# A change to a kernel

A Trainium2 kernel in raw Bass. Each change is traced through the code before it is run; then its result is given, and at the end why.

## The inputs

From the reference program:

~~~python
D_MODEL = 1024
BATCH = 1
SEQ = 2048
DEPTH = 2
CHUNK = 64
N_MIXERS = 2
N_ATTN_LAYERS = (DEPTH + 1) // 2
N_RNN_LAYERS = DEPTH // 2
ATTN_HEADS = 16
ATTN_HEAD_DIM = D_MODEL // ATTN_HEADS
ATTN_WIDTH = ATTN_HEADS * ATTN_HEAD_DIM
Q_BLOCK = 128
RNN_WIDTH = D_MODEL
RNN_BLOCK_WIDTH = 256
RNN_BLOCKS = RNN_WIDTH // RNN_BLOCK_WIDTH
CONV_WIDTH = 4
LRU_C = 8.0
DEEPNORM_ALPHA = (2.0 * DEPTH) ** 0.25
DEEPNORM_BETA = (8.0 * DEPTH) ** -0.25
LN_EPS = 1e-5
kernel_name = "fox_rglru_deepnorm_hybrid"
_drawn_inputs = setup_inputs
def setup_inputs(seed: int = 0) -> dict:
    key = jax.random.key(seed)
    ks = jax.random.split(key, 16)
    nA, nR = N_ATTN_LAYERS, N_RNN_LAYERS
    f32 = jnp.float32
    x = jax.random.normal(ks[0], (BATCH, SEQ, D_MODEL), f32)
    ln_g = 1.0 + 0.02 * jax.random.normal(ks[1], (DEPTH, D_MODEL), f32)
    ln_b = 0.02 * jax.random.normal(ks[2], (DEPTH, D_MODEL), f32)
    attn_w_in = jax.random.normal(ks[3], (nA, D_MODEL, 4 * ATTN_WIDTH + ATTN_HEADS), f32) * D_MODEL ** -0.5
    attn_b_f = jax.random.uniform(ks[4], (nA, ATTN_HEADS), f32, 1.0, 4.0)
    attn_w_out = jax.random.normal(ks[5], (nA, ATTN_WIDTH, D_MODEL), f32) * (ATTN_WIDTH ** -0.5 * DEEPNORM_BETA)
    rnn_w_in = jax.random.normal(ks[6], (nR, D_MODEL, 2 * RNN_WIDTH), f32) * D_MODEL ** -0.5
    rnn_conv_w = jax.random.normal(ks[7], (nR, CONV_WIDTH, RNN_WIDTH), f32) * CONV_WIDTH ** -0.5
    rnn_conv_b = 0.02 * jax.random.normal(ks[8], (nR, RNN_WIDTH), f32)
    rnn_w_a = jax.random.normal(ks[9], (nR, RNN_BLOCKS, RNN_BLOCK_WIDTH, RNN_BLOCK_WIDTH), f32) * RNN_BLOCK_WIDTH ** -0.5
    rnn_b_a = 0.02 * jax.random.normal(ks[10], (nR, RNN_WIDTH), f32)
    rnn_w_i = jax.random.normal(ks[11], (nR, RNN_BLOCKS, RNN_BLOCK_WIDTH, RNN_BLOCK_WIDTH), f32) * RNN_BLOCK_WIDTH ** -0.5
    rnn_b_i = 0.02 * jax.random.normal(ks[12], (nR, RNN_WIDTH), f32)
    a0 = jax.random.uniform(ks[13], (nR, RNN_WIDTH), f32, 0.9, 0.999)
    rnn_lambda = jnp.log(a0) - jnp.log1p(-a0)
    rnn_w_out = jax.random.normal(ks[14], (nR, RNN_WIDTH, D_MODEL), f32) * (RNN_WIDTH ** -0.5 * DEEPNORM_BETA)
    return {
        "x": x, "ln_g": ln_g, "ln_b": ln_b,
        "attn_w_in": attn_w_in, "attn_b_f": attn_b_f, "attn_w_out": attn_w_out,
        "rnn_w_in": rnn_w_in, "rnn_conv_w": rnn_conv_w, "rnn_conv_b": rnn_conv_b,
        "rnn_w_a": rnn_w_a, "rnn_b_a": rnn_b_a, "rnn_w_i": rnn_w_i, "rnn_b_i": rnn_b_i,
        "rnn_lambda": rnn_lambda, "rnn_w_out": rnn_w_out,
    }
def setup_inputs(seed=0):
    import zlib
    import numpy as np
    out = dict(_drawn_inputs(seed))
    spreads = {}
    factors = {'rnn_conv_b': 5.87, 'rnn_b_a': 64.0, 'rnn_b_i': 55.859}
    for name, (base, spread) in spreads.items():
        noise = np.random.default_rng([zlib.crc32(name.encode()), seed]).standard_normal(out[name].shape)
        drawn = base * np.exp(spread * noise) if base else spread * noise
        out[name] = __import__('jax').numpy.asarray(drawn.astype(out[name].dtype))
    for name, factor in factors.items():
        out[name] = (out[name] * factor).astype(out[name].dtype)
    return out
~~~

## The kernel

This version passes the check below. Parts that the changes do not touch are left out, as marked.

~~~python
import itertools
from contextlib import ExitStack
import concourse.bass as bass
from concourse import mybir
P = 128
BANK = 512
ALU = mybir.AluOpType
ACT = mybir.ActivationFunctionType
F32 = mybir.dt.float32
F32R = mybir.dt.float32r
BF16 = mybir.dt.bfloat16
AX_X = mybir.AxisListType.X
HEADS = 16
HEAD_DIM = 64
# ... lines 15 to 32 left out
def project(nc, stage, x, w, groups, gate_bias=None, cum=None):
# ... lines 34 to 38 left out
    S, D = x.shape
# ... lines 40 to 63 left out
    with ExitStack() as ctx:
# ... lines 65 to 110 left out
        def sync(sp, behind):
# ... lines 112 to 125 left out
            def store(t):
# ... lines 127 to 136 left out
                elif kind == "rows":
# ... lines 138 to 313 left out
        def vector(dve, behind):
# ... lines 315 to 331 left out
            def take_low(t):
# ... lines 333 to 339 left out
                if scale != 1.0:
                    nc.vector.scalar_tensor_tensor(out=lo, in0=source(kind, s), scalar=scale, in1=raw(hi),
                                                   op0=ALU.mult, op1=ALU.subtract).then_inc(evac_l, 1)
# ... lines 343 to 351 left out
            def forget_sums(n):
# ... lines 353 to 355 left out
                if n:
                    nc.vector.tensor_copy(last[:, 0:1], fcum[:, BANK - 1:BANK]).then_inc(f_dve, 1)
                else:
                    nc.vector.memset(last[:, 0:1], 0.0).then_inc(f_dve, 1)
                dve.wait_ge(f_dve, 6 * n + 3)
                nc.vector.tensor_tensor_scan(fcum, fe, fo, last[:, 0:1], ALU.add, ALU.add).then_inc(f_scan, 1)
                dve.wait_ge(f_scan, n + 1)
                nc.vector.tensor_copy(f_out[n][0].bitcast(F32R), fcum).then_inc(f_dve, 1)
                nc.vector.tensor_scalar(f_out[n][2].bitcast(F32R), fcum, -1.0, None, ALU.mult).then_inc(f_dve, 1)
                dve.wait_ge(f_dve, 6 * n + 5)
                nc.vector.tensor_tensor(f_out[n][1], fcum, f_out[n][0], ALU.subtract).then_inc(f_dve, 1)
                dve.wait_ge(f_dve, 6 * n + 6)
                nc.vector.tensor_scalar(f_out[n][3], f_out[n][1], -1.0, None, ALU.mult).then_inc(f_dve, 1)
            for t in range(4):
                low(t)
            split(0, 1, 1)
            for c in range(NS):
                for b in range(4):
                    if b == 3 and c + 1 < NS:
                        low(4 * c + 7)
                    take_low(4 * c + b)
                    if b < 3 and c + 1 < NS:
                        low(4 * c + 4 + b)
                    if c == 0 and b < MT:
                        split(1, b, 2)
                    if c == 2 and b == 3:
                        split_forget()
                    if c + 1 == NS and b == 1:
                        split(2, None, 3)
            nc.vector.memset(fo, 0.0).then_inc(f_dve, 1)
            for strip in range(2, LAST):
                if strip + 1 < LAST:
                    split(strip + 1, None, (strip + 1) // 2 + 2)
                for q in range(TILES):
                    take_low(strip * TILES + q)
                    if strip == 2 and q % 2 == 0:
                        forget_sums(q // 2)
                behind(strip)
        HELD["project"] = {
            "programs": (sync, gpsimd, tensor, scalar, vector), "last": LAST - 1,
            "products": lambda e: e.wait_ge(products, LAST * TILES),
            "out": lambda e: e.wait_ge(evac_h, LAST * TILES),
            "strip": lambda e, strip: e.wait_ge(products, tile_done(strip)),
            "weights": lambda e: e.wait_ge(w_split, piece(LAST - 1)),
            "stored": lambda e, strips: [e.wait_ge(stored[s], 16 * strips * TILES // RING) for s in range(RING)],
            "forget": lambda e: (e.wait_ge(f_stored, 64 * NS), e.wait_ge(f_prod, NS)),
            "summed": lambda e: (e.wait_ge(f_dve, 6 * NS + 1), e.wait_ge(f_scan, NS)),
        }
def wait(engine, sem, value):
    if not isinstance(value, int) or value > 0:
        engine.wait_ge(sem, value)
def alternate(m, n, lag=0):
    return sorted([(0, j) for j in range(m)] + [(1, j) for j in range(n)], key=lambda x: (x[1] + lag * x[0], x[0]))
def attend(nc, stage, qs, ks, vs, gs, cum, ys):
    pa, ident = HELD.pop("project"), HELD["ident"]
    pa_sync, pa_gpsimd, pa_tensor, pa_scalar, pa_vector = pa["programs"]
    S = qs.shape[2]
    D = qs.shape[1]
    QT = S // P
    GT = QT // 2
    GW = 2 * P
    STEPS = 2 * QT
    GROUPS = 2 * GT
    PAIRS = D // HEAD_DIM // 2
    PB = BANK // P
    n_chunks = [(s % QT) // PB + 1 for s in range(STEPS)]
    first = [sum(n_chunks[:s]) for s in range(STEPS)]
    CH = sum(n_chunks)
    ROWS = 4
    TURN_LAG = 3
    SKIP = 3
    SB, TB = 2, 4
    HG = GT // 2
    LAG = 4
    AR = LAG + 2
    ALL = GROUPS * PAIRS
    assert CH % SB == 0 and CH % TB == 0 and GROUPS % 4 == 0
    def chunks_before(it, s):
        return it * CH + first[s] if s >= 0 else it * CH - CH + first[s + STEPS]
    def width(s, j):
# ... lines 436 to 442 stand in the diff
    LOWS = CH - SPLITS
    assert S == 4 * BANK and ROWS == PB
    def lows_before(it, c):
        return it * LOWS + c - splits_in[c] if c >= 0 else (it - 1) * LOWS + c + CH - splits_in[c + CH]
    with ExitStack() as ctx:
        a = Alloc(nc, ctx, stage)
        q1, q2, k1, k2, val, probs, ph, pl = ({} for _ in range(8))
        def rows(t, name, k, dt=F32R):
            t[k] = a.sb(f"{name}{k}", [P, S], dt)
        def values(k):
            val[k] = a.sb(f"val{k}", [P, QT, P], F32R)
        def turned_rows(t, name, k):
            t[k] = a.sb(f"{name}{k}", [P, QT, GW], F32R)
        rows(q1, "q1_", 0)
        rows(q2, "q2_", 0)
        rows(k1, "k1_", 0)
        rows(probs, "probs", 0, F32)
        rows(k1, "k1_", 1)
        rows(k2, "k2_", 1)
        turned_rows(ph, "ph", 0)
        rows(q1, "q1_", 1)
        rows(q2, "q2_", 1)
        turned_rows(pl, "pl", 0)
        values(1)
        rows(probs, "probs", 1, F32)
        rows(k2, "k2_", 0)
        values(0)
        turned_rows(ph, "ph", 1)
        turned_rows(pl, "pl", 1)
        for k in range(2, ROWS):
            rows(probs, "probs", k, F32)
        gate = a.sb("gate", [HEAD_DIM, 4, GW])
        low_sum = a.sb("low_sum", [HEAD_DIM, 2, GW])
        scale = a.sb("scale", [HEAD_DIM, 2, HG, GW])
        att = a.sb("att", [HEAD_DIM, AR, GW])
        y = a.sb("y", [HEAD_DIM, GW])
        yh = a.sb("yh", [HEAD_DIM, 2, GW], F32R)
        yl = a.sb("yl", [HEAD_DIM, 2, GW], F32R)
        rden_rows = a.sb("rden_rows", [2 * HG, 2, P])
        copied = a.sb("copied", [P, PB, P])
        a.sb("free", [P, P])
        mask = a.sb("mask", [P, BANK])
        least = a.sb("least", [P, ROWS, PB])
        den = a.sb("den", [P, 2, 2 * HG])
        rden = a.sb("rden", [P, 2, 2 * HG])
        sps = [a.ps(f"sps{i}", [P, BANK]) for i in range(SB)]
        tps = [a.ps(f"tps{i}", [P, PB, P]) for i in range(TB)]
        ops = [a.ps(f"ops{i}", [P, 2, GW]) for i in range(2)]
        inverse_sums = nc.dram_tensor("inverse_sums", (2, HG * GW), F32, kind="Internal").ap()
        def result(n):
            if n < ALL - LAG:
                return yh[:, n % 2, :], yl[:, n % 2, :]
            return scale[:, n // HG % 2, n % HG, :].bitcast(F32R), gate[:, n % 4, :].bitcast(F32R)
        waited = a.sem("waited")
        const_ready = a.sem("const_ready")
        ones_ready = [a.sem(f"ones_ready{i}") for i in range(2)]
        head_loaded = [a.sem(f"head_loaded{i}") for i in range(2)]
        val_loaded = [a.sem(f"val_loaded{i}") for i in range(2)]
        first_rows = [a.sem(f"first_rows{i}") for i in range(S // BANK)]
        first_val = [a.sem(f"first_val{i}") for i in range(S // BANK)]
        gate_loaded = [a.sem(f"gate_loaded{i}") for i in range(4)]
        y_stored = [a.sem(f"y_stored{i}") for i in range(2)]
        scored = a.sem("scored")
        scores_out = a.sem("scores_out")
        probs_ready = a.sem("probs_ready")
        turned = a.sem("turned")
        high_out = a.sem("high_out")
        low_out = a.sem("low_out")
        split_high = a.sem("split_high")
        split_out = a.sem("split_out")
        weighed = a.sem("weighed")
        rden_ready = a.sem("rden_ready")
        rden_turned = a.sem("rden_turned")
        rden_out = a.sem("rden_out")
        rden_stored = a.sem("rden_stored")
        scale_loaded = [a.sem(f"scale_loaded{i}") for i in range(2)]
        moved = a.sem("moved")
        summed = a.sem("summed")
        scaled = a.sem("scaled")
        gated = a.sem("gated")
        y_ready = a.sem("y_ready")
        def beside_row(s, j):
            return j == 0 and s % QT < 3 * PB
# ... lines 526 to 533 left out
        def sync(sp, behind):
# ... lines 535 to 554 left out
                    sp.dma_start(raw(val[0][:, c * PB:(c + 1) * PB, :]),
                                 vs[at, 0:1, :].rearrange("(t p) h e -> p t (h e)", p=P)).then_inc(first_val[c], 16)
            def load_head(it, hp):
                h = 2 * it + hp
                rows = head_rows(h)
                one = bass.ds(h, 1) if not isinstance(h, int) else slice(h, h + 1)
                wait(sp, scored, chunks_before(it, QT * (hp + 1)) - CH if hp == 0 else it * CH)
                wait(sp, weighed, it * GROUPS - GT if hp == 0 else it * GROUPS)
                sp.sem_inc(waited, 1)
                lo, hi = slice(0, HEAD_DIM), slice(HEAD_DIM, P)
                A = HEAD_DIM
                for n, (dst, src) in enumerate(((q1[hp][lo, :], qs[0, rows, :]), (q1[hp][hi, :], qs[0, rows, :]),
                                 (k1[hp][lo, :], ks[0, rows, :]), (k1[hp][hi, :], ks[1, rows, :]),
                                 (q2[hp][lo, :], qs[1, rows, :]), (k2[hp][lo, :], ks[0, rows, :]),
                                 (q2[hp][A + 2:A + 4, :], cum[2:4, one, :].rearrange("k h s -> (k h) s")),
                                 (k2[hp][A:A + 2, :], cum[0:2, one, :].rearrange("k h s -> (k h) s")))):
                    if n == 6 and hp and isinstance(it, int) and it == 0:
                        sp.wait_ge(ones_ready[1], 2)
                    sp.dma_start(raw(dst), src).then_inc(head_loaded[hp], 16)
                sp.dma_start(raw(val[hp][:, :, :]), vs[:, one, :].rearrange("(t p) h e -> p t (h e)", p=P))\
                    .then_inc(val_loaded[hp], 16)
            def load_gate(n):
                h, c = n // GT, n % GT * GW
                wait(sp, gated, 2 * (n - 3))
                sp.dma_start(gate[:, n % 4, :], gs[head_rows(h), c:c + GW]).then_inc(gate_loaded[n % 4], 16)
            def store_rden(f):
                sp.wait_ge(rden_out, f + 1)
                sp.dma_start(inverse_sums[f % 2].rearrange("(e p) -> e p", p=P), rden_rows[:, f % 2, :])\
                    .then_inc(rden_stored, 16)
            def load_scale(f):
                wait(sp, gated, 2 * HG * (f - 1))
                sp.wait_ge(rden_stored, 16 * (f + 1))
                sp.dma_start(scale[:, f % 2, :, :].rearrange("p g s -> p (g s)"),
                             inverse_sums[f % 2].partition_broadcast(HEAD_DIM)).then_inc(scale_loaded[f % 2], 16)
            def store_y(n):
                h, c = n // GT, n % GT * GW
                sp.wait_ge(y_ready, n + 1)
                for l, t in enumerate(result(n)):
                    sp.dma_start(ys[l, head_rows(h), c:c + GW], raw(t)).then_inc(y_stored[n % 2], 16)
            pa_sync(sp, lambda q: load_first_head(q) if q < S // BANK else None)
            pa["products"](sp)
            load_gate(0)
            load_gate(1)
            load_head(0, 1)
            pa["stored"](sp, pa["last"] + 1)
            for n in range(ALL):
                if n + 2 < ALL - LAG + 2:
                    load_gate(n + 2)
                if n == 0:
                    store_rden(0)
                    load_scale(0)
                if n % HG == HG - 2 and n + 2 < ALL:
                    store_rden(n // HG + 1)
                if n % HG == HG - 1 and n + 1 < ALL:
                    load_scale(n // HG + 1)
                store_y(n)
                if n == ALL - LAG - 1:
                    for m in range(ALL - LAG + 2, ALL):
                        load_gate(m)
                behind(n)
                ahead = n + LAG + 1
                if ahead % GROUPS == 0 and ahead < ALL:
                    load_head(ahead // GROUPS, 1)
                if ahead % GROUPS == GT and ahead // GROUPS + 1 < PAIRS:
                    load_head(ahead // GROUPS + 1, 0)
        def gpsimd(pool):
            pa_gpsimd(pool)
            pa["summed"](pool)
            nc.gpsimd.memset(mask[:, :], 0.0).then_inc(const_ready, 1)
            pool.wait_ge(const_ready, 1)
            nc.gpsimd.affine_select(out=mask[:, BANK - P:], in_=mask[:, BANK - P:], compare_op=ALU.is_ge, fill=MASKED,
                                    base=0, pattern=[[-1, P]], channel_multiplier=1).then_inc(const_ready, 1)
            pa["products"](pool)
            pool.wait_ge(const_ready, 2)
            nc.gpsimd.memset(raw(q2[1][HEAD_DIM:HEAD_DIM + 4, :]), 1.0).then_inc(ones_ready[1], 1)
            pool.wait_ge(ones_ready[1], 1)
            nc.gpsimd.memset(raw(k2[1][HEAD_DIM:HEAD_DIM + 4, :]), 1.0).then_inc(ones_ready[1], 1)
            pool.wait_ge(ones_ready[1], 2)
            pa["stored"](pool, pa["last"] + 1)
            def add_halves(n):
# ... lines 635 to 653 stand in the diff
                c, n = first[s] + j, width(s, j) // P
                at = (slice(None), slice(j * PB, j * PB + n), slice(i % 2 * P, (i % 2 + 1) * P))
                pool.wait_ge(high_out, it * CH + c + 1)
                nc.gpsimd.tensor_copy(ph[g % 2][at], copy_of(s, j)).then_inc(split_high, 1)
# ... lines 658 to 664 stand in the diff
                        if on_pool(s, j):
                            split(it, s, j)
                n = (k - TURN_LAG - 3) // 2
# ... lines 668 to 674 stand in the diff
                hp, i = s // QT, s % QT
                if isinstance(it, int) and it == 0 and hp == 0:
                    if i % PB == 0 and j == 0:
                        pe.wait_ge(first_rows[i // PB], 128)
                elif i == 0 and j == 0:
                    wait(pe, head_loaded[hp], 128 * (it + hp))
                c = first[s] + j
                w = width(s, j)
                out = sps[c % SB][:, 0:w]
                wait(pe, scores_out, it * CH + c - SB + 1)
                keys = slice(j * BANK, j * BANK + w)
                K = HEAD_DIM + 4
                nc.tensor.matmul(out, q1[hp][:, i * P:(i + 1) * P], k1[hp][:, keys], start=True, stop=False)
                nc.tensor.matmul(out, q2[hp][0:K, i * P:(i + 1) * P], k2[hp][0:K, keys], start=False, stop=True)\
                    .then_inc(scored, 1)
            def turn(it, s, j):
                if j == 0:
                    wait(pe, probs_ready, it * STEPS + s + 1)
                c = first[s] + j
                past = chunks[c - TB]
                if on_pool(*past):
                    wait(pe, high_out, it * CH + c - TB + 1)
                else:
                    wait(pe, low_out, lows_before(it, c - TB) + 1)
                if it == 0 and c == 0:
                    pa["out"](pe)
                for k in range(width(s, j) // P):
                    t0 = (j * PB + k) * P
                    mm = nc.tensor.transpose(tps[c % TB][:, k, :], probs[s % ROWS][:, t0:t0 + P], ident[:, :])
                mm.then_inc(turned, 1)
            def weigh(it, g, lo, hi):
                hp, gh, b = g // GT, g % GT, g % 2
                KT = 2 * gh + 2
                if lo == 0:
                    if isinstance(it, int) and it == 0 and hp == 0:
                        if gh % 2 == 0:
                            pe.wait_ge(first_val[gh // 2], 16)
                    elif gh == 0:
                        wait(pe, val_loaded[hp], 16 * (it + hp))
                    c = first[2 * g + 1] + n_chunks[2 * g + 1]
                    wait(pe, low_out, it * LOWS + c - splits_in[c])
                    wait(pe, split_out, it * SPLITS + splits_in[c])
                    wait(pe, moved, 2 * (it * GROUPS + g - 1))
                    if g % HG == 0:
                        wait(pe, rden_out, (it * GROUPS + g) // HG)
                for kt in range(lo, hi):
                    c0 = P if kt == KT - 1 else 0
                    for t in (ph, pl):
                        mm = nc.tensor.matmul(ops[b][:, 0, c0:GW], val[hp][:, kt, :], t[b][:, kt, c0:GW],
                                              start=(kt == 0 and t is ph), stop=(kt == KT - 1 and t is pl))
                if hi == KT:
                    mm.then_inc(weighed, 1)
                    if g % HG == HG - 2:
                        f = (it * GROUPS + g) // HG
                        wait(pe, rden_ready, f + 1)
                        nc.tensor.transpose(ops[b][0:2 * HG, 1, 0:P], rden[:, f % 2, :], ident[:, :]).then_inc(rden_turned, 1)
            def step(it, s, begun):
                t_it, t_s = (it, s - TURN_LAG) if s >= TURN_LAG else (it - 1, s - TURN_LAG + STEPS)
                g = (s - TURN_LAG - 2) // 2
                w_it, w_g = (it, g) if g >= 0 else (it - 1, g + GROUPS)
                turning = (s >= TURN_LAG or begun) and t_s < STEPS
                weighing = (g >= 0 or begun) and w_g < GROUPS
                KT = 2 * (w_g % GT) + 2
                lo, hi = (0, KT // 2) if (s - TURN_LAG) % 2 == 0 else (KT // 2, KT)
                scoring = s < STEPS
                scores_now = n_chunks[s] if scoring else 0
                parts = max(scores_now + (n_chunks[t_s] if turning else 0), 1)
                turns = n_chunks[t_s] if turning else 0
                order = alternate(scores_now, turns, -1)
                for j in range(parts):
                    if order and order[j][0]:
                        turn(t_it, t_s, order[j][1])
                    elif order:
                        score(it, s, order[j][1])
                    if weighing:
                        k0, k1_ = (lo + (hi - lo) * max(j + d - SKIP, 0) // max(parts - SKIP, 1) for d in range(2))
                        if j + 1 == parts:
                            k1_ = hi
                        if k1_ > k0:
                            weigh(w_it, w_g, k0, k1_)
            for s in range(STEPS):
                step(0, s, False)
            for it in range(1, PAIRS):
                for s in range(STEPS):
                    step(it, s, True)
            for s in range(STEPS, STEPS + 2 + TURN_LAG):
                step(PAIRS - 1, s, True)
        def scalar(act, beside):
            pa_scalar(act)
            pa["products"](act)
            def exps(it, s):
                i, g = s % QT, s // 2
                w = (i + 1) * P
                wait(act, scores_out, it * CH + first[s] + n_chunks[s])
                f = (it * GROUPS + g) // HG
                wait(act, rden_ready, f - 1)
                nc.scalar.activation(probs[s % ROWS][:, 0:w], probs[s % ROWS][:, 0:w], ACT.Exp,
                                     bias=least[:, s % ROWS, n_chunks[s] - 1:n_chunks[s]], scale=-1.0,
                                     accum_out=den[:, f % 2, s % (2 * HG):s % (2 * HG) + 1]).then_inc(probs_ready, 1)
            def high(it, s, j):
                i, g = s % QT, s // 2
# ... lines 776 to 786 left out
            def move(it, g):
# ... lines 788 to 791 left out
                if n % HG == HG - 2:
                    f = n // HG
                    act.wait_ge(rden_turned, f + 1)
                    wait(act, rden_stored, 16 * (f - 1))
                    nc.scalar.activation(rden_rows[:, f % 2, :], ops[b][0:2 * HG, 1, 0:P], ACT.Copy).then_inc(rden_out, 1)
                wait(act, summed, n - 1)
                wait(act, gated, 2 * (n - AR + 1))
                nc.scalar.activation(att[:, n % AR, :], ops[b][0:HEAD_DIM, 0, :], ACT.Copy).then_inc(moved, 1)
                nc.scalar.activation(low_sum[:, b, :], ops[b][HEAD_DIM:P, 0, :], ACT.Copy).then_inc(moved, 1)
            def step(it, s, begun):
                def at(d, run):
# ... lines 803 to 805 left out
                    elif n < 0 and begun:
                        run(it - 1, n + STEPS)
                at(TURN_LAG, lambda t, n: [high(t, n, j) for j in range(n_chunks[n])])
                at(1, exps)
                if (s - TURN_LAG) % 2 == 0:
                    at(TURN_LAG + 3, lambda t, n: move(t, n // 2))
            for s in range(STEPS):
                step(0, s, False)
            for it in range(1, PAIRS):
                for s in range(STEPS):
                    step(it, s, True)
                    if it == PAIRS - 1:
                        beside(s)
            for s in range(STEPS, STEPS + 3 + TURN_LAG):
                step(PAIRS - 1, s, False)
        def vector(dve, beside):
# ... lines 822 to 830 left out
            def take(it, s, j):
# ... lines 832 to 844 left out
                else:
                    nc.vector.tensor_scalar(out, scores, 1.0, before, ALU.mult, ALU.min, accum_out=found)\
                        .then_inc(scores_out, 1)
            def low(it, s, j):
                i, g = s % QT, s // 2
# ... lines 850 to 854 left out
            def invert(it, g):
                f = (it * GROUPS + g) // HG
                if g % HG == HG - 1:
# ... lines 858 to 860 left out
            def finish(n):
                f = n // HG
                dve.wait_ge(y_ready, n)
                dve.wait_ge(gate_loaded[n % 4], 16 * (n // 4 + 1))
                dve.wait_ge(scale_loaded[f % 2], 16 * (f // 2 + 1))
                nc.vector.tensor_tensor(gate[:, n % 4, :], scale[:, f % 2, n % HG, :], gate[:, n % 4, :], ALU.mult)\
                    .then_inc(scaled, 1)
                dve.wait_ge(scaled, n + 1)
                dve.wait_ge(summed, n + 1)
                high_, low_ = result(n)
                nc.vector.tensor_tensor(high_, att[:, n % AR, :], gate[:, n % 4, :], ALU.mult).then_inc(gated, 1)
                nc.vector.tensor_tensor(y[:, :], att[:, n % AR, :], gate[:, n % 4, :], ALU.mult).then_inc(gated, 1)
                dve.wait_ge(gated, 2 * n + 2)
                nc.vector.tensor_tensor(low_, y[:, :], raw(high_), ALU.subtract).then_inc(y_ready, 1)
            def step(it, s, begun):
                def at(d, run):
# ... lines 877 to 879 left out
                    elif n < 0 and begun:
                        run(it - 1, n + STEPS)
                t_it, t_s = (it, s - TURN_LAG) if s >= TURN_LAG else (it - 1, s - TURN_LAG + STEPS)
                turning = (s >= TURN_LAG or begun) and t_s < STEPS
# ... lines 884 to 896 left out
            for it in range(1, PAIRS):
                for s in range(STEPS):
                    step(it, s, True)
                    if it == PAIRS - 1:
                        beside(s)
            for s in range(STEPS, STEPS + 3 + TURN_LAG):
                step(PAIRS - 1, s, False)
            for n in range(ALL - LAG, ALL):
                finish(n)
        HELD["attend"] = {
            "programs": (sync, gpsimd, tensor, scalar, vector),
            "scored": lambda e: e.wait_ge(scored, (PAIRS - 1) * CH + first[QT]),
            "last_scored": lambda e: e.wait_ge(scored, PAIRS * CH),
            "weighed": lambda e, n: e.wait_ge(weighed, n),
            "turned": lambda e: e.wait_ge(turned, PAIRS * CH),
            "scores_out": lambda e: e.wait_ge(scores_out, PAIRS * CH),
            "low_out": lambda e: (e.wait_ge(low_out, PAIRS * LOWS), e.wait_ge(split_out, PAIRS * SPLITS)),
            "moved": lambda e: (e.wait_ge(moved, 2 * ALL), e.wait_ge(rden_out, ALL // HG)),
# ... lines 915 to 919 left out
def recur(nc, stage, us, gs, conv_w, conv_b, w_a, b_a, w_i, b_i, lam, w_out, x1, ln_g, ln_b, out):
# ... lines 921 to 925 left out
    S, D = x1.shape
# ... lines 927 to 930 left out
    CT = 2
    STEPS = BLOCKS * NC
# ... lines 933 to 983 left out
    with ExitStack() as ctx:
# ... lines 985 to 1010 left out
        gate = a.sb("gate", [P, CT, BANK])
# ... lines 1012 to 1025 left out
        yl, yh = a_.bitcast(F32R), q_.bitcast(F32R)
# ... lines 1027 to 1090 left out
        gated = a.sem("gated")
# ... lines 1092 to 1104 left out
        def _(sp):
# ... lines 1106 to 1152 left out
            def load_gate(n):
                wait(sp, y_split, 2 * n)
                stored_through(sp, tile_of(n // NC * 4 + 3, n % NC))
                sp.dma_start(gate[:, :, :], g_v[:, features(n), positions(n)]).then_inc(g_loaded, 16)
            def store_y(n):
                for k, y in enumerate((yh, yl)):
# ... lines 1159 to 1284 left out
        def _(pool):
            def scale_rows(r, n):
                m = ST * r + n
                pool.wait_ge(normed, m + 1)
                nc.gpsimd.tensor_tensor(residual(r, n), residual(r, n), gain[:, :], ALU.mult).then_inc(gained, 1)
# ... lines 1290 to 1303 left out
        def _(pe):
# ... lines 1305 to 1311 left out
            def merge_tile(r, n):
# ... lines 1313 to 1316 left out
                elif n < 2:
# ... lines 1318 to 1413 left out
        def _(act):
# ... lines 1415 to 1438 left out
            def nonlinear(n):
# ... lines 1440 to 1445 left out
                wait(act, gated, n)
# ... lines 1447 to 1515 left out
        def _(dve):
# ... lines 1517 to 1526 left out
            def add_rows(r, n):
# ... lines 1528 to 1531 left out
                nc.vector.scalar_tensor_tensor(out=row, in0=row, scalar=ALPHA, in1=m_psum(r, n)[:, :, :],
                                               op0=ALU.mult, op1=ALU.add).then_inc(summed, 1)
# ... lines 1534 to 1541 left out
            def norm_rows(r, n):
# ... lines 1543 to 1546 left out
                nc.vector.tensor_scalar(residual(r, n), residual(r, n), mean_var[:, b, 0:1], rstd[:, b, 1:2],
                                        ALU.subtract, ALU.mult).then_inc(normed, 1)
            def last_rows():
# ... lines 1550 to 1553 left out
                for h in range(DH):
                    dve.wait_ge(m_products, m + h + 1)
                    nc.vector.scalar_tensor_tensor(out=halves[:, h, :], in0=halves[:, h, :], scalar=ALPHA,
                                                   in1=m_psum(1, n)[:, h, :], op0=ALU.mult, op1=ALU.add).then_inc(summed, 1)
# ... lines 1558 to 1567 left out
                for h in range(DH):
                    cols = slice(h * BANK, (h + 1) * BANK)
                    nc.vector.scalar_tensor_tensor(out=halves[:, h, :], in0=halves[:, h, :], scalar=mean_var[:, b, 0:1],
                                                   in1=gain[:, cols], op0=ALU.subtract, op1=ALU.mult).then_inc(normed, 1)
                    dve.wait_ge(normed, m + h + 1)
                    nc.vector.scalar_tensor_tensor(out=halves[:, h, :], in0=halves[:, h, :], scalar=rstd[:, b, 1:2],
                                                   in1=shift[:, cols], op0=ALU.mult, op1=ALU.add).then_inc(last_shifted, 1)
# ... lines 1575 to 1594 left out
            def convolve(n):
                for k in range(HALO):
                    for t in range(CT):
# ... lines 1598 to 1603 left out
                        nc.vector.scalar_tensor_tensor(out=uc[n % 2][:, t, :], in0=u[:, t, k:k + BANK],
                                                       scalar=column(par[:, k, :], n, t), in1=uc[n % 2][:, t, :],
                                                       op0=ALU.mult, op1=ALU.add).then_inc(convolved, 1)
# ... lines 1607 to 1612 left out
            def feed(n):
                dve.wait_ge(sig, 2 * CT * (n + 1))
                nc.vector.tensor_tensor(i_, i_, uc[n % 2][:, :, :], ALU.mult).then_inc(inputs, 1)
            def remainder(n):
                dve.wait_ge(squared, n + 1)
                dve.wait_ge(decayed, 2 * CT * (n + 1))
                nc.vector.scalar_tensor_tensor(out=r_, in0=q_, scalar=1.0, in1=r_, op0=ALU.add, op1=ALU.mult)\
                    .then_inc(rest, 1)
            def scan(n):
                dve.wait_ge(rooted, n + 1)
                dve.wait_ge(inputs, n + 1)
                nc.vector.tensor_tensor(i_, i_, r_, ALU.mult).then_inc(fed, 1)
# ... lines 1625 to 1627 left out
                for t in range(CT):
                    nc.vector.tensor_tensor_scan(i_[:, t, :], a_[:, t, :], i_[:, t, :], carry[:, t:t + 1] if n % NC else 0.0,
                                                 ALU.mult, ALU.add).then_inc(scanned, 1)
# ... lines 1631 to 1633 left out
                nc.vector.tensor_tensor(gate[:, :, :], gate[:, :, :], i_, ALU.mult).then_inc(gated, 1)
                dve.wait_ge(gated, n + 1)
                nc.vector.tensor_copy(yh, gate[:, :, :]).then_inc(y_split, 1)
                dve.wait_ge(y_split, 2 * n + 1)
                nc.vector.tensor_tensor(yl, gate[:, :, :], raw(yh), ALU.subtract).then_inc(y_split, 1)
            def parameters():
# ... lines 1640 to 1645 left out
                own(nc.vector.tensor_tensor(T(T_REC), T(T_REC), T(T_SAME), ALU.mult))
                own(nc.vector.tensor_tensor(T(T_REC), T(T_REC), T(T_EXP), ALU.mult))
                own(nc.vector.tensor_scalar(T(T_SP), par[:, LAM, :], -1.0, 0.0, ALU.mult, ALU.max))
                own(nc.vector.tensor_tensor(T(T_SP), T(T_SP), T(T_REC), ALU.add))
                nc.vector.tensor_scalar(decay[:, :], T(T_SP), LRU_C, None, ALU.mult).then_inc(decay_ready, 1)
                nc.vector.tensor_scalar(ndecay[:, :], T(T_SP), -LRU_C, None, ALU.mult).then_inc(decay_ready, 1)
# ... lines 1652 to 1715 left out
def build(nc, t, out):
    _, S, D = t["x"].shape
# ... lines 1718 to 1749 left out
~~~

## The check

Each version is built for the chip and then run in the instruction-level simulator with its race detector on. The run must end, and the outputs must be finite and agree with the reference within bounds. A version can fail by a data race, a semaphore race, a deadlock, NaN or inf, wrong values, a read of memory that it has not written, or a refusal by the build. The simulator fills memory that was never written with NaN and refuses most reads of bytes that still belong to an earlier tile. The race detector takes semaphore waits and drains, with what follows from them, as order. Queue order serves between TensorE's matmuls and transposes, except in the row-tile case below; on another engine it does not order a compute instruction's write after an earlier compute instruction's read, whatever the distance. It also counts as data races, when nothing orders them, two engines on one PSUM bank and 32-partition quadrant, reads included; two matmuls from different row tiles of one tiling mode into one bank and quadrant; and two Pool instructions in which different Q7 cores both read or both write the same 16 partitions, the cores being counted from each operand's start partition. A wait on an engine's compute instruction covers its earlier compute instructions. Most reads of SBUF or PSUM bytes last written under another tensor's name are refused, padding included.

## Change 1, to the kernel above

~~~diff
--- before.py
+++ after.py
@@ -436,7 +436,7 @@
         return min(BANK, (s % QT + 1) * P - j * BANK)
     def on_pool(s, j):
         i = s % QT
-        return QT // 2 <= i < 3 * QT // 4 and (j == 0 or j == 1 and i % 2 == 0)
+        return QT // 2 <= i < 3 * QT // 4 and j == 0
     chunks = [(s, j) for s in range(STEPS) for j in range(n_chunks[s])]
     splits_in = [sum(on_pool(*c) for c in chunks[:n]) for n in range(CH + 1)]
     SPLITS = splits_in[CH]
@@ -635,19 +635,22 @@
                 pool.wait_ge(moved, 2 * n + 2)
                 nc.gpsimd.tensor_tensor(att[:, n % AR, :], att[:, n % AR, :], low_sum[:, n % 2, :], ALU.add)\
                     .then_inc(summed, 1)
-            def finish(n):
-                b, f = n % 2, n // HG
+            def scale_gate(n):
+                f = n // HG
                 pool.wait_ge(gate_loaded[n % 4], 16 * (n // 4 + 1))
                 pool.wait_ge(scale_loaded[f % 2], 16 * (f // 2 + 1))
                 nc.gpsimd.tensor_tensor(gate[:, n % 4, :], scale[:, f % 2, n % HG, :], gate[:, n % 4, :], ALU.mult)\
                     .then_inc(scaled, 1)
+            def finish(n):
+                b = n % 2
                 wait(pool, y_stored[b], 32 * (n // 2))
                 wait(pool, scaled, n + 1)
                 wait(pool, summed, n + 1)
                 wait(pool, y_ready, n)
-                nc.gpsimd.tensor_tensor(yh[:, b, :], att[:, n % AR, :], gate[:, n % 4, :], ALU.mult).then_inc(gated, 1)
                 nc.gpsimd.tensor_tensor(y[:, :], att[:, n % AR, :], gate[:, n % 4, :], ALU.mult).then_inc(gated, 1)
-                wait(pool, gated, 2 * n + 2)
+                pool.wait_ge(gated, 2 * n + 1)
+                nc.gpsimd.tensor_copy(yh[:, b, :], y[:, :]).then_inc(gated, 1)
+                pool.wait_ge(gated, 2 * n + 2)
                 nc.gpsimd.tensor_tensor(yl[:, b, :], y[:, :], raw(yh[:, b, :]), ALU.subtract).then_inc(y_ready, 1)
             def split(it, s, j):
                 i, g = s % QT, s // 2
@@ -658,7 +661,7 @@
                 pool.wait_ge(split_high, it * SPLITS + splits_in[c] + 1)
                 nc.gpsimd.tensor_tensor(pl[g % 2][at], copy_of(s, j), raw(ph[g % 2][at]), ALU.subtract)\
                     .then_inc(split_out, 1)
-            for k in range(PAIRS * STEPS + TURN_LAG + 3):
+            for k in range(PAIRS * STEPS + TURN_LAG + 4):
                 if 0 <= k - TURN_LAG < PAIRS * STEPS:
                     it, s = divmod(k - TURN_LAG, STEPS)
                     for j in range(n_chunks[s]):
@@ -668,7 +671,9 @@
                 if k % 2 == 1 and n >= 0:
                     add_halves(n)
                     if n >= LAG:
-                        finish(n - LAG)
+                        scale_gate(n - LAG)
+                elif n >= LAG:
+                    finish(n - LAG)
         def tensor(pe):
             pa_tensor(pe)
             def score(it, s, j):
~~~

### Trace

1. The diff, in order.
 - `on_pool(s, j)`: the clause `j == 1 and i % 2 == 0` goes. This alters `splits_in`, `SPLITS`, `LOWS`, and which chunks Pool splits into `ph`/`pl`.
 - Pool's `finish(n)` is cut in two. `scale_gate(n)` multiplies `gate[:, n % 4, :]` by `scale` and increments `scaled`.
 - The new `finish(n)` writes `y` first, waits `gated >= 2n + 1`, copies `y` into `yh[:, b, :]`, waits `gated >= 2n + 2`, then writes `yl`.
 - Pool's outer loop is one trip longer: `TURN_LAG + 4` in place of `+ 3`.
 - The call site: on odd `k`, `add_halves(n)` then `scale_gate(n - LAG)`; on the other trips, `elif n >= LAG: finish(n - LAG)`.

2. Constants. S = 2048 gives QT = 16, GT = 8, STEPS = 32, GROUPS = 16, HG = 4. D = 1024 gives PAIRS = 8. ALL = 128, LAG = 4, AR = 6, TURN_LAG = 3, PB = 4. Before the change the Pool loop ran `k` from 0 to 261; afterwards it runs to 262.

3. `on_pool`. Question: does some count still assume the removed chunks? For i = 8..11 only j = 0 remains, so each pass has 4 Pool chunks per head, 8 in all (SPLITS = 8). CH is the sum of `n_chunks`: per head 4·(1+2+3+4) = 40, so CH = 80 and LOWS = 72. `splits_in`, `lows_before`, the TensorE waits `it * LOWS + c - splits_in[c]` and `it * SPLITS + splits_in[c]`, and the `low_out` entry of the `HELD` waits all derive from the function. The bodies of `high`, `low` and `copy_of` are partly left out; every printed count follows `on_pool`. In `turn`, `past = chunks[c - TB]` picks `high_out` or `low_out` through the same function. Nothing printed contradicts the smaller set.

4. New operands in `finish`. `nc.gpsimd.tensor_copy(yh[:, b, :], y[:, :])` is SBUF to SBUF on 64 partitions, with `yh` in F32R and `y` in the default dtype. No PSUM operand occurs, so the Trainium skill's ban on GpSimd touching PSUM is respected. The reader of `y` runs after `pool.wait_ge(gated, 2 * n + 1)`, and the subtraction after `2 * n + 2`. Order between the three is by semaphore, which the GPSIMD page demands where cores could differ.

5. Reuse of `y` and `yh`. Question: can `finish(n + 1)` overwrite `y` while `yl` of trip n still reads it? `wait(pool, y_ready, n + 1)` at the next trip stands before the write, and `yl` increments `y_ready`. `yh[:, b, :]` is guarded by `y_stored[b] >= 32 * (n // 2)`, two stores of 16 per group. Both accesses are ordered.

6. `gated` now counts `y` then `yh`, two per group, as before. ACT's `wait(act, gated, 2 * (n - AR + 1))` guards `att`; `att` is read only by the first of the two instructions, and the total is 2 per group, so that guard still covers the read. SP's `load_gate` wait `2 * (n - 3)` releases slot n % 4 after group n − 4 is gated, also covered.

7. The call order, by hand. `n = (k - TURN_LAG - 3) // 2` is `(k - 6) // 2`.
 - k = 7: n = 0, odd, `add_halves(0)`.
 - k = 8: n = 1, even, `n >= 4` false.
 - k = 9, 11, 13: n = 1, 2, 3, so `add_halves(1)`, `(2)`, `(3)`; `n >= LAG` false, so no `scale_gate`.
 - k = 14: (14 − 6) // 2 = 4, even, so the `elif` holds and `finish(0)` is issued.
 - k = 15: (15 − 6) // 2 = 4, odd, `add_halves(4)` and `scale_gate(0)`.
 Thus the even trip that shares a value of n comes before the odd trip, and `finish(0)` stands ahead of `scale_gate(0)` in Pool's stream.

8. Does `finish(0)` really block? Its lines: `wait(pool, y_stored[0], 0)` emits nothing, since the helper skips integers that are not positive. `wait(pool, scaled, n + 1)` is `wait_ge(scaled, 1)` and is emitted. The question is whether anyone other than a later Pool instruction raises `scaled`.
 - Pool's `scale_gate(0)` is issued at k = 15, behind the blocked wait; the wait is on the same in-order instruction stream.
 - VectorE's `finish(n)` also increments `scaled`, but the printed calls are `for n in range(ALL - LAG, ALL)`, n = 124..127, after all its steps, and each first does `dve.wait_ge(y_ready, n)`, at least 124. `y_ready` is raised by Pool's `finish`, which has not run once.
 So `scaled` stays 0. Lines 884 to 896 of the vector program are left out; the vector `finish` with its `y_ready` wait could not raise `scaled` early for group 0 without altering the counts of the passing version, in which Pool raises it for groups 0 to 123.

9. How the stop spreads. Pool holds at k = 14, so `add_halves(4)` never runs and `summed` stays at 4. ACT's `move` for n = 6 waits `gated >= 2 * (6 - 6 + 1)` = 2, never met; even sooner, n = 6 needs `summed >= 5`, never met. `move(5)` needs `summed >= 4` and still passes. SP's `store_y(0)` waits `y_ready >= 1`. No engine can release another: a closed wait.

10. Middle and last trips show the same inversion. k = 134: n = 64, `finish(60)`, while `scale_gate(60)` sits at k = 135. At k = 262, n = 128 gives `finish(124)`, a group that belongs to VectorE's closing loop and is not scaled by Pool. That would be a second fault, with `y_ready` and `gated` over-counted and two engines writing, but it lies far behind the first block and is never reached.

11. Before the stop, Pool issues its splits for s = 8..11 at k = 11..14, chunk j = 0 each; the new `split` order is unchanged from the printed lines. No unordered access was found among instructions that execute before k = 14's wait.

12. Weighing. The inversion in step 7 is certain on every schedule, since it depends only on integer arithmetic and Pool's own program order. The extra `finish(124)` ranks below it, being unreachable. The forecast is a hang: Pool waits for `scaled >= 1`, which only its own later `scale_gate(0)` supplies.

Verdict before the run: it deadlocks (chance of passing: 2 in 100).

### Result

The version deadlocked.

~~~text
DeadlockException: Deadlock detected!
simulate(): machine quiescent with 6 timeline(s) still parked — deadlock:
  Core 0: DVE waits for ACT, ACT waits for PL, PL waits for DVE.
  Core 0: DVE is stuck at I-25398 (TensorTensor, kernel.py:858): at_high_out (Sem158) is 41 and must be >= 42. ACT I-21249 (Activation, kernel.py:791) would add 1, but comes 4 instructions after I-21244, where ACT is stuck; 598 more instructions would add to it.
  Core 0: ACT is stuck at I-21244 (EventSemaphore, just before kernel.py:804): at_summed (Sem170) is 4 and must be >= 5. PL I-2219 (TensorTensor, kernel.py:636) would add 1, but comes 4 instructions after I-2212, where PL is stuck; 123 more instructions would add to it.
  Core 0: PL is stuck at I-2212 (EventSemaphore, just before kernel.py:650): at_scaled (Sem171) is 0 and must be >= 1. DVE I-28418 (TensorTensor, kernel.py:871) would add 1, but comes 2027 instructions after I-25398, where DVE is stuck; 127 more instructions would add to it.
  Core 0: SP is stuck at I-536 (DMACopy, kernel.py:593): at_y_ready (Sem173) is 0 and must be >= 1. PL I-2217 (TensorTensor, kernel.py:654) would add 1, but comes 3 instructions after I-2212, where PL is stuck; 128 more instructions would add to it.
  Core 0: PE is stuck at I-9378 (EventSemaphore, just before kernel.py:728): at_low_out (Sem159) is 37 and must be >= 38. DVE I-25398 (TensorTensor, kernel.py:858) would add 1, but DVE is stuck at it; 538 more instructions would add to it.
~~~

## Trying a fix

Steps 7 and 8 found this fault: PL is stuck with `at_scaled` at 0 where 1 is needed, in `finish(0)` at k = 14, ahead of `scale_gate(0)`. The even trip must take the group scaled one trip earlier; that also removes the stray `finish(124)`.

~~~diff
--- before.py
+++ after.py
@@ -673,6 +673,6 @@
                     if n >= LAG:
                         scale_gate(n - LAG)
-                elif n >= LAG:
-                    finish(n - LAG)
+                elif n > LAG:
+                    finish(n - LAG - 1)
         def tensor(pe):
             pa_tensor(pe)
~~~

`scale_gate(0)` now runs at k = 15 and `finish(0)` at k = 16; the last trip, k = 262, runs `finish(123)`, leaving 124 to 127 to VectorE. ACT's `move(6)` needs `gated >= 2`, which precedes `add_halves(6)` at k = 19, so the ring of six closes no new wait. The remaining risk is a fault in the left-out split or copy lines, or in the F32R copy, hidden by the first stop; it looks small. Chance of passing: 88 in 100.

The patched version passed the check.

The pass confirms the order `scale_gate(0)` at k = 15, `finish(0)` at k = 16, and shows that the left-out split and copy lines and the F32R copy, where the forecast put the remaining risk, hide no fault that this check finds. The patched version was not run on a chip. The patch cures the fault, adds no wait and keeps the whole change; each `finish` is issued one even trip later than the failing version placed it.

## Why change 1 failed

Rule, from the code: Pool's waits stand in its own program order, so a wait cannot be met by a Pool instruction placed behind it. Before the change one `finish(n)` held both halves, with the multiplication that raises `scaled` written above `wait(pool, scaled, n + 1)`, so no trip count could invert them.

A chip would hang too: the Trainium skill's page on debugging hangs names an unsatisfiable set of semaphore waits as a cause. No chip run is shown.

The trace in hindsight. Step 7 decided it, with step 8 closing the other sources of `scaled`. Step 9 holds as well: the message shows ACT and SP at the waits that it names. Steps 3 and 8 leaned on left-out lines (`high`, `low`, `copy_of`, and part of the vector step). The message supports step 3, since 41 `high_out` minus 4 Pool chunks is 37 `low_out`. It supports step 8, since it counts 128 instructions that would add to `at_scaled`: by the code, 124 from Pool's `scale_gate` and 4 from VectorE's closing loop. The one that it names is VectorE's, which stands behind VectorE's own stop; Pool's `scale_gate(0)`, which is due first, stands behind Pool's own wait.

The second fault of step 10, `finish(124)`, is real in the failing version: the message counts 129 instructions that would add to `at_y_ready`, against 128 groups. The patched version does not have it, because at k = 262 n is 128 and `finish(n - LAG - 1)` is `finish(123)`. What `finish(124)` would have done is not run.

To carry over. When one call is split in two and spread over alternate loop trips on one engine, compute the shared index for an adjacent even and odd trip and for the last trip, and check that the half that raises the semaphore is issued before the half that waits on it.
